# A change to a kernel

A Trainium2 kernel in Tile. Each change is traced through the code before it is run; then its result is given, and at the end why.

## The inputs

From the reference program:

~~~python
D_MODEL = 1024
BATCH = 1
SEQ = 2048
DEPTH = 1
HEAD_DIM = 64
A_HEADS = 6
A_WIDTH = A_HEADS * HEAD_DIM
GMLP_CHUNK = 128
POOL_WINDOWS = (2, 4, 8, 16)
B_GROUPS = len(POOL_WINDOWS)
B_GROUP_DIM = 64
B_WIDTH = B_GROUPS * B_GROUP_DIM
DILATED_CONFIGS = ((128, 1), (512, 4), (2048, 16))
C_HEADS_PER_GROUP = 2
C_GROUPS = len(DILATED_CONFIGS)
C_HEADS = C_GROUPS * C_HEADS_PER_GROUP
C_WIDTH = C_HEADS * HEAD_DIM
C_OUT_WIDTH = C_HEADS_PER_GROUP * HEAD_DIM
MIX_WIDTH = A_WIDTH + B_WIDTH + C_WIDTH
IN_WIDTH = 2 * A_WIDTH + B_WIDTH + 3 * C_WIDTH
OUT_WIDTH = A_WIDTH + B_WIDTH + C_OUT_WIDTH
N_BUCKETS = 32
MAX_DISTANCE = 1024
MEM_LEN = 256
X_HEADS = 4
X_HEAD_DIM = D_MODEL // X_HEADS
D_FF = 128 * ((8 * D_MODEL // 3 + 127) // 128)
CONV_WIDTH = 3
EPS = 1e-6
NEG_INF = -1e30
kernel_name = "hybrid_gmlp_pool_dilated_encoder"
~~~

The reference program's inputs, by name, type and shape:

~~~text
x: float32 [1, 2048, 1024]
mem: float32 [1, 256, 1024]
rel_table: float32 [32, 6]
mem_norm_g: float32 [1024]
norm_mix_g: float32 [1, 1024]
w_in: float32 [1, 1024, 2176]
b_in: float32 [1, 2176]
gmlp_v_g: float32 [1, 6, 64]
gmlp_w_s: float32 [1, 6, 128, 128]
gmlp_b_s: float32 [1, 6, 128]
pool_w: float32 [1, 4, 64, 64]
pool_b: float32 [1, 4, 64]
pool_scale: float32 [1, 256]
w_out: float32 [1, 768, 1024]
b_out: float32 [1, 1024]
norm_mem_g: float32 [1, 1024]
xattn_w_q: float32 [1, 1024, 1024]
xattn_w_kv: float32 [1, 1024, 2048]
xattn_w_o: float32 [1, 1024, 1024]
xattn_b_o: float32 [1, 1024]
norm_ffn_g: float32 [1, 1024]
ffn_w_up: float32 [1, 1024, 5632]
ffn_b_up: float32 [1, 5632]
ffn_conv_w: float32 [1, 3, 5632]
ffn_conv_b: float32 [1, 5632]
ffn_w_down: float32 [1, 2816, 1024]
ffn_b_down: float32 [1, 1024]
final_norm_g: float32 [1024]
~~~

## The kernel

This version passes the check below. Parts that the changes do not touch are left out, as marked.

~~~python
import math
from contextlib import ExitStack
import numpy as np
import concourse.bass as bass
import concourse.tile as tile
from concourse import mybir
from concourse.masks import make_identity
F32 = mybir.dt.float32
F32R = mybir.dt.float32r
I32 = mybir.dt.int32
AF = mybir.ActivationFunctionType
ALU = mybir.AluOpType
AX = mybir.AxisListType
PSUM = bass.MemoryType.PSUM
DRAM = bass.MemoryType.DRAM
P = 128
S = 2048
D = 1024
KD = D // P
NS = S // P
FF = 2816
NF = FF // P
EPS = 1e-6
class Ctx:
# ... lines 25 to 29 left out
    def rsqrt(self, pool, ss, n, width, tag):
        nc = self.nc
        v = pool.tile([P, n], F32, name="rs_v", tag="rs_v" + tag)
        y = pool.tile([P, n], F32, name="rs_y", tag="rs_y" + tag)
        c = pool.tile([P, n], F32, name="rs_c", tag="rs_c" + tag)
        nc.vector.tensor_scalar(v, ss, 1.0 / width, EPS, op0=ALU.mult, op1=ALU.add)
        nc.vector.tensor_scalar(y.bitcast(I32), v.bitcast(I32), 1, None, op0=ALU.arith_shift_right)
        nc.vector.tensor_scalar(y.bitcast(I32), y.bitcast(I32), -1, 0x5F3759DF, op0=ALU.mult, op1=ALU.add)
        for _ in range(3):
            nc.vector.tensor_tensor(c, y, y, op=ALU.mult)
            nc.vector.scalar_tensor_tensor(c, c, -0.5, v, op0=ALU.mult, op1=ALU.mult)
            nc.vector.scalar_tensor_tensor(y, c, 1.5, y, op0=ALU.add, op1=ALU.mult)
        return y
    def split_w(self, pool, src, hi_tag, name, n, hi_eng="pool", lo_eng="dve"):
        nc = self.nc
        hi = pool.tile([P, n], F32R, name=name + "h", tag=hi_tag + "h")
        lo = pool.tile([P, n], F32R, name=name + "l", tag=hi_tag + "l")
        if hi_eng == "pool":
            nc.gpsimd.tensor_scalar(hi, src, 1.0, 1.0, op0=ALU.mult, op1=ALU.mult)
        else:
            nc.scalar.activation(hi, src, AF.Copy)
        eng = nc.vector if lo_eng == "dve" else nc.gpsimd
        eng.tensor_tensor(lo, src, hi.bitcast(F32), op=ALU.subtract)
        return hi, lo
    def mm3(self, out, a, b, start, stop):
        mm = self.nc.tensor.matmul
        mm(out, a[0], b[0], start=start, stop=False)
        mm(out, a[0], b[1], start=False, stop=False)
        mm(out, a[1], b[0], start=False, stop=stop)
    def norm_rows(self, xts, sq, small, width, tag):
        nc = self.nc
        n = len(xts)
        ss = small.tile([P, n], F32, name="ss", tag="ss" + tag)
        for j, xt in enumerate(xts):
            nc.scalar.activation(sq(), xt, AF.Square, accum_out=ss[:, j:j + 1])
        r = self.rsqrt(small, ss, n, width, tag)
        for j, xt in enumerate(xts):
            nc.gpsimd.tensor_scalar(xt, xt, r[:, j:j + 1], 1.0, op0=ALU.mult, op1=ALU.mult)
    def transpose_split(self, xts, widths, g, psum, ptag, hi, lo):
        nc = self.nc
        tot = sum(widths)
        for k in range(KD):
            pt = psum.tile([P, 512], F32, name="pt", tag=ptag)
            for j, xt in enumerate(xts):
                nc.tensor.transpose(pt[:, j * P:(j + 1) * P], xt[:, k * P:(k + 1) * P], self.ident)
            nc.scalar.activation(hi[:, k, :tot], pt[:, :tot], AF.Copy, scale=g[:, k:k + 1])
            nc.vector.scalar_tensor_tensor(lo[:, k, :tot], pt[:, :tot], g[:, k:k + 1],
                                           hi[:, k, :tot].bitcast(F32), op0=ALU.mult, op1=ALU.subtract)
def ffn(cx, x2, w_up, b_up, conv, w_down, b_down, gn, g_fin, out):
    tc, nc = cx.tc, cx.nc
    H = S // 2
# ... lines 81 to 97 stand in the diff
        gk = one.tile([P, KD], F32, name="gk")
        nc.sync.dma_start(gk, gn)
        carry = one.tile([P, 2 * NF, 4], F32, name="carry")
        cols = {0: [(0, 384), (384, 384), (768, 258)], 1: [(1026, 382), (1408, 384), (1792, 256)]}
        def load_w(pl, tag, src):
# ... lines 103 to 109 stand in the diff
                xt = stp.tile([P, D], F32, name="st", tag="st")
                nc.sync.dma_start(xt, x2[s * P:(s + 1) * P])
                xts.append(xt)
            m = len(xts)
            ss = sm.tile([P, 2, 4], F32, name="ss", tag="ss")
            for j, xt in enumerate(xts):
                for i in range(2):
                    nc.scalar.activation(tp.tile([P, 512], F32, name="sq", tag="t"), xt[:, i * 512:(i + 1) * 512],
                                         AF.Square, accum_out=ss[:, i, j:j + 1])
            st_ = sm.tile([P, 4], F32, name="st_", tag="st_")
            nc.vector.tensor_tensor(st_[:, :m], ss[:, 0, :m], ss[:, 1, :m], op=ALU.add)
# ... lines 121 to 131 stand in the diff
                nc.scalar.activation(hi[:, k, :n], sl, AF.Copy, scale=gk[:, k:k + 1])
                nc.vector.scalar_tensor_tensor(lo[:, k, :n], sl, gk[:, k:k + 1], hi[:, k, :n].bitcast(F32),
                                               op0=ALU.mult, op1=ALU.subtract)
            return hi, lo
        def up_tile(half, f, hts):
            wh, wl = load_w(wup, "wu", w_up[f])
            u = up.tile([P, H + 4], F32, name="u", tag="u")
            if half == 0:
                nc.gpsimd.memset(u[:, 0:1], 0.0)
            else:
                nc.gpsimd.tensor_copy(u[:, 0:3], carry[:, f, 0:3])
                nc.gpsimd.memset(u[:, H + 1:H + 2], 0.0)
            pos = 1 if half == 0 else 3
            for (c0, n), (hh, hl) in zip(cols[half], hts):
                pu = psu.tile([P, 512], F32, name="pu", tag="pu")
                for k in range(KD):
                    a = (wh[:, k * P:(k + 1) * P], wl[:, k * P:(k + 1) * P])
                    cx.mm3(pu[:, :n], a, (hh[:, k, :n], hl[:, k, :n]), k == 0, k == KD - 1)
                nc.scalar.activation(u[:, pos:pos + n], pu[:, :n], AF.Identity, bias=vec[:, 0, f:f + 1])
# ... lines 151 to 163 left out
        def act_tile(half, f, hts):
            gt = up_tile(half, f, hts)
            for t in gt:
                nc.scalar.activation(t, t, AF.Silu)
            vt = up_tile(half, f + NF, hts)
            ah = actp.tile([P, H], F32R, name="ah", tag="ah")
            al = actp.tile([P, H], F32R, name="al", tag="al")
            for i in range(2):
                sl = slice(i * 512, (i + 1) * 512)
                nc.vector.tensor_tensor(gt[i], gt[i], vt[i], op=ALU.mult)
                nc.scalar.activation(ah[:, sl], gt[i], AF.Copy)
                nc.vector.tensor_tensor(al[:, sl], gt[i], ah[:, sl].bitcast(F32), op=ALU.subtract)
            return ah, al
        def down(acc, acts, wds):
            for s in range(8):
                for d in range(2):
                    pd = psd.tile([P, 512], F32, name="pd", tag="pd")
                    for i, (a, w) in enumerate(zip(acts, wds)):
                        sl = slice(s * P, (s + 1) * P)
                        dl = slice(d * 512, (d + 1) * 512)
# ... lines 184 to 211 stand in the diff
                                         AF.Square, accum_out=ss[:, i:i + 1])
                nc.vector.tensor_tensor(ss[:, 2:3], ss[:, 0:1], ss[:, 1:2], op=ALU.add)
# ... lines 214 to 220 stand in the diff
    with ExitStack() as es:
        pool = lambda name, bufs, **k: es.enter_context(tc.tile_pool(name=name, bufs=bufs, **k))
        one = pool("a_one", 1)
        hp = pool("a_h", 2)
# ... lines 225 to 268 stand in the diff
            for k in range(KD):
                sl = slice(k * P, (k + 1) * P)
                cx.mm3(pz, (wh[:, sl], wl[:, sl]), (ht[0][:, k], ht[1][:, k]), k == 0, k == KD - 1)
            z = evp.tile([P, 512], F32, name="zt", tag="zt")
            nc.scalar.activation(z, pz, AF.Identity, bias=bt[:, b:b + 1])
            nc.scalar.dma_start(zt[b, :, c * 512:(c + 1) * 512], z)
        def za(c, ht):
            u = vp.tile([P, 4, AH, 64], F32, name="u", tag="u")
            v = vp.tile([P, 4, AH, 64], F32, name="v", tag="v")
            for j in range(4):
                for i, t in ((1, v), (0, u)):
                    pz = ps.tile([P, 512], F32, name="pz", tag="pz")
                    for k in range(KD):
                        sl = slice(j * P, (j + 1) * P)
                        cx.mm3(pz[:, :AW], (ht[0][:, k, sl], ht[1][:, k, sl]),
                               tuple(w[:, k % 2, :] for w in wa[i][k // 2]), k == 0, k == KD - 1)
                    tj = t[:, j].rearrange("p h e -> p (h e)")
                    nc.vector.tensor_tensor(tj, pz[:, :AW], ba[:, i * AW:(i + 1) * AW], op=ALU.add)
                    nc.scalar.activation(tj, tj, AF.Gelu_apprx_tanh)
            sq = vp.tile([P, 4, AH, 64], F32, name="vsq", tag="vl")
            nc.gpsimd.tensor_tensor(sq, v, v, op=ALU.mult)
            ss = sm.tile([P, 4, AH], F32, name="vss", tag="vss")
# ... lines 291 to 293 left out
            nc.vector.tensor_tensor(v, v, r4.unsqueeze(3).to_broadcast([P, 4, AH, 64]), op=ALU.mult)
            nc.gpsimd.tensor_tensor(v, v, vg.rearrange("p (h e) -> p h e", h=AH).unsqueeze(1)
                                    .to_broadcast([P, 4, AH, 64]), op=ALU.mult)
            vh = vp.tile([P, 4, AH, 64], F32R, name="vh", tag="vh")
            vl = vp.tile([P, 4, AH, 64], F32R, name="vl", tag="vl")
            nc.scalar.activation(vh, v, AF.Copy)
            nc.vector.tensor_tensor(vl, v, vh.bitcast(F32), op=ALU.subtract)
            return u, vh, vl
        def gate(c, u, vh, vl):
            for h in range(AH):
                pg = pst.tile([P, 512], F32, name="pt", tag="pt")
                p4 = pg[:, :256].rearrange("p (n e) -> p n e", n=4)
                sl = slice(h * P, (h + 1) * P)
                cx.mm3(p4, (ws[0][:, sl], ws[1][:, sl]), (vh[:, :, h], vl[:, :, h]), True, True)
                nc.vector.scalar_tensor_tensor(u[:, :, h], p4, bs[:, h:h + 1], u[:, :, h], op0=ALU.add, op1=ALU.mult)
            for i in range(3):
                pt = pst.tile([P, 512], F32, name="pt", tag="pt")
                for j in range(4):
                    uj = u[:, j].rearrange("p h e -> p (h e)")
                    nc.tensor.transpose(pt[:, j * P:(j + 1) * P], uj[:, i * P:(i + 1) * P], cx.ident)
# ... lines 314 to 327 stand in the diff
        nc.sync.dma_start(vg, v_g.to_broadcast([P, AW]))
# ... lines 329 to 334 stand in the diff
            for b in range(11):
                t_block(c, b, ht)
                if b == 1 and c < 3:
# ... lines 338 to 369 stand in the diff
        pool = lambda name, bufs, **k: es.enter_context(tc.tile_pool(name=name, bufs=bufs, **k))
        one = pool("m_one", 1)
# ... lines 372 to 382 stand in the diff
        psp = pool("m_psp", 2, space=PSUM)
        pso = pool("m_pso", 2, space=PSUM)
        psk = pool("m_psk", 2, space=PSUM)
        BW = 2560
        og = {g: dr.tile([S, 132], F32, name=f"og{g}") for g in (1, 2)}
        def group(g):
            d = DIL[g]
            L = S // d
            pad = 0 if d == 16 else 64
            LP = L + 2 * pad
            nkt = 1 if d == 16 else 2
            W = nkt * P
            nt = LP // P
            nb = L // P
            def stage(b, pd, dup):
                t = big.tile([P, BW], F32, name="big", tag="big")
                n = (L + 2 * pd) * d
                if pd:
                    nc.gpsimd.memset(t[:, :pd * d], 0.0)
                    nc.gpsimd.memset(t[:, n - pd * d:n], 0.0)
# ... lines 403 to 408 left out
            q, kh, kl = [], [], []
            for a in range(2):
                s = stage(5 + g, pad, a)
                h = qk.tile([P, d, LP], F32R, name=f"kh{a}", tag=f"kh{a}")
                lo = qk.tile([P, d, LP], F32R, name=f"kl{a}", tag=f"kl{a}")
# ... lines 414 to 427 left out
            for i0 in range(0, n, 4):
# ... lines 429 to 433 left out
                nc.scalar.activation(vh[:, i0:i0 + m], pt[:, :m], AF.Copy)
                nc.vector.tensor_tensor(vl[:, i0:i0 + m], pt[:, :m], vh[:, i0:i0 + m].bitcast(F32), op=ALU.subtract)
            mid = qk.tile([P, 2, 256], F32, name="mid", tag="mid")
            for a in range(2):
                off = 192 - pad
                src = tt[g, a, off:off + P * (WB - 1)].rearrange("(q w) -> q w", w=WB - 1)
                nc.sync.dma_start(mid[:, a, :W], src[:, :W])
            masks = [mid, mid, mid]
            if pad:
                for i, sl in ((0, slice(0, 64)), (2, slice(192, 256))):
                    m = qk.tile([P, 2, 256], F32, name=f"mk{i}", tag=f"mk{i}")
                    nc.gpsimd.tensor_copy(m, mid)
                    nc.gpsimd.memset(m[:, :, sl], -1e30)
                    masks[i] = m
            def block(r, b, oe):
                mk = masks[0 if b == 0 else 2 if b == nb - 1 else 1]
                pl = psl.tile([P, 2, 256], F32, name="pl", tag="pl")
                qs = slice(b * P, (b + 1) * P)
                ks = slice(b * P, b * P + W)
# ... lines 453 to 465 stand in the diff
                    for t in range(nkt):
                        nc.tensor.transpose(pt[:, a * nkt + t], lg[:, a, t * P:(t + 1) * P], cx.ident)
                n2 = 2 * nkt
                ph = wk.tile([P, 4, P], F32R, name="ph", tag="ph")
                pl_ = wk.tile([P, 4, P], F32R, name="pl_", tag="pl_")
                nc.scalar.activation(ph[:, :n2], pt[:, :n2], AF.Copy)
                nc.vector.tensor_tensor(pl_[:, :n2], pt[:, :n2], ph[:, :n2].bitcast(F32), op=ALU.subtract)
                po = pso.tile([P, P], F32, name="po", tag="po")
                for a in range(2):
                    es_ = slice(a * 64, (a + 1) * 64)
                    for t in range(nkt):
                        i = a * nkt + t
                        vi = r * nt + b + t
                        cx.mm3(po[:, es_], (ph[:, i], pl_[:, i]), (vh[:, vi, es_], vl[:, vi, es_]),
                               t == 0, t == nkt - 1)
                nc.scalar.activation(oe[:, 0:128], po, AF.Copy)
            return block
        def attention():
            for g in (2, 1):
                blk = group(g)
                d = DIL[g]
                ogv = og[g].rearrange("(l d) c -> d l c", d=d)
                for r in range(d):
                    for b in range(S // d // P):
                        oe = ox.tile([P, 132], F32, name="oe", tag="oe", bufs=4)
                        blk(r, b, oe)
                        nc.scalar.dma_start(ogv[r, b * P:(b + 1) * P, :], oe)
            blk = group(0)
            for c in range(4):
                e = [ox.tile([P, 4, 132], F32, name=f"e{g}", tag=f"e{g}", bufs=2 if g == 0 else 1) for g in range(3)]
                for g in (1, 2):
                    nc.sync.dma_start(e[g], og[g][c * 512:(c + 1) * 512, :].rearrange("(n p) c -> p n c", p=P))
# ... lines 498 to 508 stand in the diff
                    nc.vector.tensor_tensor(wd[:, g], e[g][:, :, 130:132], dm[:, g], op=ALU.mult)
                nc.vector.tensor_tensor(wd[:, 0], wd[:, 0], wd[:, 1], op=ALU.add)
                nc.vector.tensor_tensor(wd[:, 0], wd[:, 0], wd[:, 2], op=ALU.add)
                nc.vector.reciprocal(wd[:, 1], wd[:, 0])
                for g in range(3):
                    nc.vector.tensor_tensor(dm[:, g], dm[:, g], wd[:, 1], op=ALU.mult)
                y = [t[:, :, :128].rearrange("p n (a e) -> p n a e", a=2) for t in e]
                for g in range(3):
                    eng = nc.gpsimd if g == 1 else nc.vector
                    eng.tensor_tensor(y[g], y[g], dm[:, g].unsqueeze(3).to_broadcast([P, 4, 2, 64]), op=ALU.mult)
                nc.vector.tensor_tensor(y[0], y[0], y[2], op=ALU.add)
                nc.vector.tensor_tensor(y[0], y[0], y[1], op=ALU.add)
                pt = psp.tile([P, 4, P], F32, name="pt", tag="pt")
                for j in range(4):
                    nc.tensor.transpose(pt[:, j], e[0][:, j, :128], cx.ident)
                yo = wk.tile([P, 512], F32, name="yo", tag="yo", bufs=1)
                nc.scalar.activation(yo, pt.rearrange("p a e -> p (a e)"), AF.Copy)
                nc.scalar.dma_start(yt[5, :, c * 512:(c + 1) * 512], yo)
        def pooling(i):
# ... lines 528 to 531 left out
            wh, wl = cx.split_w(pp, bw, "pw", "pw", P)
# ... lines 533 to 538 left out
            for c in range(4):
# ... lines 540 to 550 left out
                for step in range(2 + 2 * i):
                    lo, hi = ((1, 0), (1, 1), (2, 2), (4, 4))[step]
                    v0, v1 = v0 + lo, v1 - hi
                    last = step == 1 + 2 * i
# ... lines 555 to 562 left out
                if c == 0:
                    nc.vector.tensor_tensor(sv[:, 0:8], sv[:, 0:8], vec[:, 4:12], op=ALU.mult)
                if c == 3:
                    nc.vector.tensor_tensor(sv[:, 504:], sv[:, 504:], vec[:, 12:20], op=ALU.mult)
                nc.vector.scalar_tensor_tensor(sv, sv, vec[:, 2:3], z[:, M:M + 512], op0=ALU.mult, op1=ALU.subtract)
                h, l = cx.split_w(pp, sv, "pzs", "pzs", 512)
                pt = psk.tile([P, 512], F32, name="pp", tag="pk")
                cx.mm3(pt, (wh, wl), (h, l), True, True)
                yo = wk.tile([P, 512], F32, name="yp", tag="ev", bufs=2)
                nc.vector.tensor_scalar(yo, pt, vec[:, 0:1], vec[:, 1:2], op0=ALU.add, op1=ALU.mult)
                nc.scalar.dma_start(yt[3 + i, :, c0:c0 + 512], yo)
        attention()
        pooling(0)
        pooling(1)
        def load_w(src):
            t = st.tile([P, D], F32, name="st", tag="st")
            nc.sync.dma_start(t, src)
            return cx.split_w(kwp, t, "kw", "kw", D)
        gk = one.tile([P, KD], F32, name="gk")
        nc.sync.dma_start(gk, gm)
# ... lines 583 to 595 stand in the diff
        ml = kvp.tile([P, KD, 256], F32R, name="ml")
        for k in range(KD):
            pt = psk.tile([P, 512], F32, name="pt", tag="pk")
            for j, mt in enumerate(mts):
                nc.tensor.transpose(pt[:, j * P:(j + 1) * P], mt[:, k * P:(k + 1) * P], cx.ident)
            nc.scalar.activation(mh[:, k], pt[:, :256], AF.Copy, scale=gk[:, k:k + 1])
# ... lines 602 to 618 stand in the diff
                        pt = psk.tile([P, 512], F32, name="pt", tag="pk")
# ... lines 620 to 628 stand in the diff
                                                 scale=gq[:, 2 * dp + j:2 * dp + j + 1])
                        nc.scalar.dma_start(a_d[2 * dp * P:(2 * dp + 2) * P, h * 256:(h + 1) * 256]
                                            .rearrange("(a p) m -> p a m", p=P), ev)
                else:
                    for mb in range(2):
# ... lines 634 to 643 stand in the diff
                            nc.scalar.activation(evf, pt, AF.Copy)
                            r0 = h * 256 + mb * P
                            nc.scalar.dma_start(vo_d[r0:r0 + P, hs], evf)
def shape_constants():
    dl = np.arange(WB) - 192
    onehot = np.zeros((3, 32, WB), np.float32)
    for g, d in enumerate(DIL):
        rel = dl * d
        ret = (rel > 0).astype(np.int32) * 16
        n = np.abs(rel)
        large = 8 + (np.log(np.maximum(n, 1) / 8) / math.log(1024 / 8) * 8).astype(np.int32)
        b = ret + np.where(n < 8, n, np.minimum(large, 15))
        onehot[g, b, np.arange(WB)] = (np.abs(dl) <= 64)
    mrow = np.where(np.abs(dl) <= 64, 0.0, -1e30).astype(np.float32)[None]
    edge = np.ones((P, 2, 16), np.float32)
    invw = np.ones((P, 2), np.float32)
    for gi, w in enumerate((2, 4, 8, 16)):
# ... lines 661 to 667 left out
def mix_out_xattn(cx, x, yt, w_out, b_out, a_d, vo_d, b_o, x1_d, x2_d):
    tc, nc = cx.tc, cx.nc
    with ExitStack() as es:
        pool = lambda name, bufs, **k: es.enter_context(tc.tile_pool(name=name, bufs=bufs, **k))
        res = pool("c_res", 1)
        st = pool("c_st", 2)
        sm = pool("c_s", 4)
        def load_w(pl, tag, src, **k):
            t = st.tile([P, D], F32, name="st", tag="st")
            nc.sync.dma_start(t, src)
            return cx.split_w(pl, t, tag, tag, D, **k)
        with ExitStack() as ea:
# ... lines 680 to 687 left out
            for s in range(NS):
                sl = slice(s * P, (s + 1) * P)
# ... lines 690 to 695 left out
                xt = yp.tile([P, D], F32, name="xt", tag="xt")
                nc.sync.dma_start(xt, x[sl])
                nc.gpsimd.tensor_tensor(xt, xt, bo, op=ALU.add)
                for h in range(2):
                    hs = slice(h * 512, (h + 1) * 512)
                    pt = ps.tile([P, 512], F32, name="pt", tag="pt")
# ... lines 702 to 710 left out
        xp = pool("c_x", 3)
        wk = pool("c_w", 2)
        ps = pool("c_ps", 2, space=PSUM)
        pst = pool("c_pst", 2, space=PSUM)
# ... lines 715 to 717 left out
        def evac(src, hi, lo, half):
            hs = slice(4 * half, 4 * half + 4)
# ... lines 720 to 723 left out
                pt = pst.tile([P, 4, P], F32, name="pt", tag="pt")
# ... lines 725 to 728 left out
        def head(s):
            sl = slice(s * P, (s + 1) * P)
            xt = xp.tile([P, D], F32, name="x1", tag="x1")
# ... lines 732 to 735 left out
            ss = sm.tile([P, 1], F32, name="ss", tag="ss")
# ... lines 737 to 740 left out
            pl = ps.tile([P, 4, 256], F32, name="pl", tag="pl")
            plf = pl.rearrange("p h m -> p (h m)")
            for h in range(2):
                hs = slice(h * 512, (h + 1) * 512)
                for k in range(KD):
                    cx.mm3(plf[:, hs], (hh[:, k], hl[:, k]), (am[k][0][:, hs], am[k][1][:, hs]), k == 0, k == KD - 1)
            mx = sm.tile([P, 4], F32, name="mx", tag="mx")
            for h in range(2):
                nc.vector.tensor_reduce(mx[:, 2 * h:2 * h + 2], pl[:, 2 * h:2 * h + 2], axis=AX.X, op=ALU.max)
            nm = sm.tile([P, 4], F32, name="nm", tag="nm")
            nc.vector.tensor_scalar(nm, mx, r, -1.0, op0=ALU.mult, op1=ALU.mult)
            dn = sm.tile([P, 4], F32, name="dn", tag="dn")
            for h in range(4):
                nc.scalar.activation(p[:, h], pl[:, h], AF.Exp, bias=nm[:, h:h + 1], scale=r,
                                     accum_out=dn[:, h:h + 1])
            rd = sm.tile([P, 4], F32, name="rd", tag="rd")
# ... lines 757 to 761 left out
        def tail(s, xt, p):
            sl = slice(s * P, (s + 1) * P)
# ... lines 764 to 766 left out
            for h in range(2):
                hs = slice(h * 512, (h + 1) * 512)
                po = psv.tile([P, 512], F32, name="po", tag="po")
                for k in range(KD):
                    cx.mm3(po, (ph[:, k], pl_[:, k]), (vm[k][0][:, hs], vm[k][1][:, hs]), k == 0, k == KD - 1)
                nc.vector.tensor_tensor(xt[:, hs], xt[:, hs], po, op=ALU.add)
            nc.scalar.dma_start(x2_d[sl], xt)
        prev = None
        for s in range(NS):
            cur = head(s)
            if prev:
                tail(s - 1, *prev)
            prev = cur
        tail(NS - 1, *prev)
def body(tc, x, gmix, w_t, b_t, w_a, b_a, v_g, w_s, b_s, rel, oh, mrow, pw, pb, psc, edge, invw, mem, gm, w_kv, w_qt,
         w_o, gmem, w_out, b_out, b_o, w_up, b_up, conv, w_down, b_down, gffn, gfin, out):
    with tc.tile_pool(name="const", bufs=1) as const, tc.tile_pool(name="scratch", bufs=1, space=DRAM) as dr:
        cx = Ctx(tc, const)
        tt = dr.tile([3, 2, P * WB + P], F32, name="tt")
        zt = dr.tile([11, P, S], F32, name="zt")
        yt = dr.tile([6, P, S], F32, name="yt")
        a_d = dr.tile([D, D], F32, name="a_d")
# ... lines 789 to 796 stand in the diff
def _layout(i):
    col = lambda v: v.reshape(-1, P).T
    blk = lambda w: w.reshape(KD, P, -1, P).transpose(2, 1, 0, 3).reshape(-1, P, D)
    w_in, b_in = i["w_in"][0], i["b_in"][0]
    onehot, mrow, edge, invw = shape_constants()
    f = dict(
        x=i["x"][0], gmix=col(i["norm_mix_g"][0]),
        w_t=blk(w_in[:, 768:]), b_t=col(b_in[768:]),
        w_a=w_in[:, :768].reshape(KD, P, 2, 384).transpose(2, 1, 0, 3).reshape(2, P, KD * 384), b_a=b_in[None, :768],
        v_g=i["gmlp_v_g"].reshape(1, 384), w_s=i["gmlp_w_s"][0].transpose(2, 0, 1).reshape(P, 768),
        b_s=i["gmlp_b_s"][0].T,
        rel=i["rel_table"], oh=onehot, mrow=mrow,
        pw=i["pool_w"][0], pb=i["pool_b"].reshape(2, P).T, psc=i["pool_scale"].reshape(2, P).T,
        edge=edge, invw=invw,
        mem=i["mem"][0], gm=col(i["mem_norm_g"]), w_kv=blk(i["xattn_w_kv"][0]), w_qt=i["xattn_w_q"][0].T,
        w_o=i["xattn_w_o"][0], gmem=col(i["norm_mem_g"][0]),
        w_out=i["w_out"][0], b_out=i["b_out"], b_o=i["xattn_b_o"],
        w_up=blk(i["ffn_w_up"][0]), b_up=i["ffn_b_up"][0].reshape(1, 2 * NF, P).transpose(2, 0, 1),
        conv=np.concatenate([i["ffn_conv_w"][0], i["ffn_conv_b"]]).reshape(4, 2 * NF, P).transpose(2, 0, 1),
        w_down=i["ffn_w_down"][0], b_down=i["ffn_b_down"], gffn=col(i["norm_ffn_g"][0]),
# ... lines 817 to 819 left out
def kernel(**inputs):
# ... lines 821 to 824 left out
    for name, a in _layout({k: np.asarray(v) for k, v in inputs.items()}).items():
        a = np.ascontiguousarray(a)
        arrays[f"in_{name}_dram"] = a
        args.append(nc.dram_tensor(f"in_{name}_dram", a.shape, mybir.dt.from_np(a.dtype), kind="ExternalInput").ap())
    args.append(nc.dram_tensor("out_0_dram", (1, S, D), F32, kind="ExternalOutput").ap()[0])
# ... lines 830 to 833 left out
~~~

## The check

Each version is built for the chip and then run in the instruction-level simulator with its race detector on. The run must end, and the outputs must be finite and agree with the reference within bounds. A version can fail by a data race, a semaphore race, a deadlock, NaN or inf, wrong values, a read of memory that it has not written, or a refusal by the build. The simulator fills memory that was never written with NaN and refuses most reads of bytes that still belong to an earlier tile. Tile gives a tile its slot at its first write; tiles of one tag take their slots in the order in which the code first writes them, while other ready work may be reordered; a deadlock over slots is found when the kernel is built.

## Change 1, to the kernel above

~~~diff
--- before.py
+++ after.py
@@ -81,17 +81,19 @@
     with ExitStack() as es:
         pool = lambda name, bufs, **k: es.enter_context(tc.tile_pool(name=name, bufs=bufs, **k))
         one = pool("f_one", 1)
-        hp = pool("f_h", 3)
         stp = pool("f_st", 3)
         wup = pool("f_wu", 3)
+        hp = pool("f_h", 1)
         wdp = pool("f_wd", 3)
         actp = pool("f_act", 3)
         accp = pool("f_acc", 8)
         up = pool("f_u", 2)
         tp = pool("f_t", 4)
         sm = pool("f_s", 2)
-        psu = pool("f_psu", 4, space=PSUM)
-        psd = pool("f_psd", 4, space=PSUM)
+        fin = pool("f_fin", 2)
+        psu = pool("f_psu", 3, space=PSUM)
+        psd = pool("f_psd", 3, space=PSUM)
+        pst = pool("f_pst", 2, space=PSUM)
         vec = one.tile([P, 5, 2 * NF], F32, name="vec")
         nc.sync.dma_start(vec[:, 0:1], b_up)
         nc.sync.dma_start(vec[:, 1:5], conv)
@@ -103,7 +105,7 @@
             st = stp.tile([P, D], F32, name="st", tag="st")
             nc.sync.dma_start(st, src)
             return cx.split_w(pl, st, tag, tag, D)
-        def prep_cols(start, n):
+        def prep_cols(i, start, n):
             s0, s1 = start // P, (start + n + P - 1) // P
             xts = []
             for s in range(s0, s1):
@@ -121,11 +123,12 @@
             r = cx.rsqrt(sm, st_[:, :m], m, D, f"{m}")
             for j, xt in enumerate(xts):
                 nc.gpsimd.tensor_scalar(xt, xt, r[:, j:j + 1], 1.0, op0=ALU.mult, op1=ALU.mult)
-            hi = hp.tile([P, KD, 384], F32R, name="hth", tag="hth")
-            lo = hp.tile([P, KD, 384], F32R, name="htl", tag="htl")
+            w = 258 if i == 2 else 384
+            hi = hp.tile([P, KD, w], F32R, name=f"hth{i}", tag=f"hth{i}")
+            lo = hp.tile([P, KD, w], F32R, name=f"htl{i}", tag=f"htl{i}")
             off = start - s0 * P
             for k in range(KD):
-                pt = psd.tile([P, 512], F32, name="pt", tag="pd")
+                pt = pst.tile([P, 512], F32, name="pt", tag="pt")
                 for j, xt in enumerate(xts):
                     nc.tensor.transpose(pt[:, j * P:(j + 1) * P], xt[:, k * P:(k + 1) * P], cx.ident)
                 sl = pt[:, off:off + n]
@@ -184,28 +187,21 @@
                         cx.mm3(pd, (a[0][:, sl], a[1][:, sl]), (w[0][:, dl], w[1][:, dl]),
                                i == 0, i == len(acts) - 1)
                     nc.vector.tensor_tensor(acc[s][:, dl], acc[s][:, dl], pd, op=ALU.add)
-        for half in range(2):
-            hts = [prep_cols(c, n) for c, n in cols[half]]
+        def load_acc(half):
+            bd = fin.tile([P, D], F32, name="bd", tag="fin")
+            nc.sync.dma_start(bd, b_down.to_broadcast([P, D]))
             acc = []
             for s in range(8):
                 a = accp.tile([P, D], F32, name="acc", tag="acc")
                 nc.sync.dma_start(a, x2[half * H + s * P:half * H + (s + 1) * P])
+                nc.gpsimd.tensor_tensor(a, a, bd, op=ALU.add)
                 acc.append(a)
-            pend = None
-            for g in range(0, NF, 2):
-                acts = [act_tile(half, g, hts)]
-                if pend:
-                    down(acc, *pend)
-                acts.append(act_tile(half, g + 1, hts))
-                pend = (acts, [load_w(wdp, "wd", w_down[f * P:(f + 1) * P]) for f in (g, g + 1)])
-            down(acc, *pend)
-            bd = stp.tile([P, D], F32, name="st", tag="st")
-            nc.sync.dma_start(bd, b_down.to_broadcast([P, D]))
-            gf = stp.tile([P, D], F32, name="st", tag="st")
+            return acc
+        def final(half, acc):
+            gf = fin.tile([P, D], F32, name="gf", tag="fin")
             nc.sync.dma_start(gf, g_fin.to_broadcast([P, D]))
             for s in range(8):
                 a = acc[s]
-                nc.gpsimd.tensor_tensor(a, a, bd, op=ALU.add)
                 ss = sm.tile([P, 4], F32, name="fs", tag="fs")
                 for i in range(2):
                     nc.scalar.activation(tp.tile([P, 512], F32, name="sq", tag="t"), a[:, i * 512:(i + 1) * 512],
@@ -214,7 +210,25 @@
                 r = cx.rsqrt(sm, ss[:, 2:3], 1, D, "f")
                 nc.vector.scalar_tensor_tensor(a, a, r, gf, op0=ALU.mult, op1=ALU.mult)
                 nc.sync.dma_start(out[half * H + s * P:half * H + (s + 1) * P], a)
-def mix_in(cx, x, gn, w_t, b_t, w_a, b_a, v_g, w_s, b_s, zt, yt):
+        hts = [prep_cols(i, c, n) for i, (c, n) in enumerate(cols[0])]
+        for half in range(2):
+            acc = None
+            pend = None
+            for g in range(0, NF, 2):
+                acts = [act_tile(half, g, hts)]
+                if acc is None:
+                    acc = load_acc(half)
+                if pend:
+                    down(acc, *pend)
+                acts.append(act_tile(half, g + 1, hts))
+                pend = (acts, [load_w(wdp, "wd", w_down[f * P:(f + 1) * P]) for f in (g, g + 1)])
+            if half == 0:
+                hts = [prep_cols(i, c, n) for i, (c, n) in enumerate(cols[1])]
+            down(acc, *pend)
+            final(half, acc)
+DIL = (1, 4, 16)
+WB = 384
+def mix_in(cx, x, gn, w_t, b_t, w_a, b_a, v_g, w_s, b_s, rel, onehot, mrow, tt, zt, yt):
     tc, nc = cx.tc, cx.nc
     AH = 6
     AW = 384
@@ -225,44 +239,53 @@
         stp = pool("a_st", 3)
         xp = pool("a_x", 4)
         wtp = pool("a_wt", 3)
-        evp = pool("a_ev", 3)
+        evp = pool("a_ev", 2)
+        sqp = pool("a_sq", 1)
         vp = pool("a_v", 1)
         sm = pool("a_s", 2)
         ps = pool("a_ps", 5, space=PSUM)
         pst = pool("a_pst", 3, space=PSUM)
+        dr = pool("a_dr", 1, space=DRAM)
         gk = one.tile([P, KD], F32, name="gk")
         nc.sync.dma_start(gk, gn)
-        def load_w(pl, tag, src, n=D):
+        def load_w(pl, tag, src, n=D, **k):
             st = stp.tile([P, D], F32, name="st", tag="st")
             nc.sync.dma_start(st[:, :n], src)
-            return cx.split_w(pl, st[:, :n], tag, tag, n)
-        def prep(c):
-            xts = []
+            return cx.split_w(pl, st[:, :n], tag, tag, n, **k)
+        def prep_load(c, j, xts):
+            xt = xp.tile([P, D], F32, name="xt", tag="xt")
+            nc.sync.dma_start(xt, x[(4 * c + j) * P:(4 * c + j + 1) * P])
+            xts.append(xt)
+        def prep_tiles():
+            return (hp.tile([P, KD, 512], F32R, name="hth", tag="hth"), hp.tile([P, KD, 512], F32R, name="htl", tag="htl"))
+        def prep_group(xts, j0, ht):
+            hi, lo = ht
+            m = len(xts)
             ss = sm.tile([P, 2, 4], F32, name="ss", tag="ss")
-            for j in range(4):
-                xt = xp.tile([P, D], F32, name="xt", tag="xt")
-                s = 4 * c + j
-                nc.sync.dma_start(xt, x[s * P:(s + 1) * P])
-                xts.append(xt)
             for j, xt in enumerate(xts):
                 for i in range(2):
-                    nc.scalar.activation(evp.tile([P, 512], F32, name="sq", tag="zt"), xt[:, i * 512:(i + 1) * 512],
+                    nc.scalar.activation(sqp.tile([P, 512], F32, name="sq", tag="sq"), xt[:, i * 512:(i + 1) * 512],
                                          AF.Square, accum_out=ss[:, i, j:j + 1])
             s4 = sm.tile([P, 4], F32, name="s4", tag="s4")
-            nc.vector.tensor_tensor(s4, ss[:, 0], ss[:, 1], op=ALU.add)
-            r = cx.rsqrt(sm, s4, 4, D, "p")
+            nc.vector.tensor_tensor(s4[:, :m], ss[:, 0, :m], ss[:, 1, :m], op=ALU.add)
+            r = cx.rsqrt(sm, s4[:, :m], m, D, "p")
             for j, xt in enumerate(xts):
                 nc.gpsimd.tensor_scalar(xt, xt, r[:, j:j + 1], 1.0, op0=ALU.mult, op1=ALU.mult)
-            hi = hp.tile([P, KD, 512], F32R, name="hth", tag="hth")
-            lo = hp.tile([P, KD, 512], F32R, name="htl", tag="htl")
+            cs = slice(j0 * P, (j0 + m) * P)
             for k in range(KD):
                 pt = pst.tile([P, 512], F32, name="pt", tag="pt")
                 for j, xt in enumerate(xts):
                     nc.tensor.transpose(pt[:, j * P:(j + 1) * P], xt[:, k * P:(k + 1) * P], cx.ident)
-                nc.scalar.activation(hi[:, k], pt, AF.Copy, scale=gk[:, k:k + 1])
-                nc.vector.scalar_tensor_tensor(lo[:, k], pt, gk[:, k:k + 1], hi[:, k].bitcast(F32),
+                nc.scalar.activation(hi[:, k, cs], pt[:, :m * P], AF.Copy, scale=gk[:, k:k + 1])
+                nc.vector.scalar_tensor_tensor(lo[:, k, cs], pt[:, :m * P], gk[:, k:k + 1], hi[:, k, cs].bitcast(F32),
                                                op0=ALU.mult, op1=ALU.subtract)
-            return hi, lo
+        def prep(c):
+            xts = []
+            for j in range(4):
+                prep_load(c, j, xts)
+            ht = prep_tiles()
+            prep_group(xts, 0, ht)
+            return ht
         def t_block(c, b, ht):
             wh, wl = load_w(wtp, "wt", w_t[b])
             pz = ps.tile([P, 512], F32, name="pz", tag="pz")
@@ -314,14 +337,27 @@
                 y = evp.tile([P, 512], F32, name="yt", tag="zt")
                 nc.scalar.activation(y, pt, AF.Copy)
                 nc.scalar.dma_start(yt[i, :, c * 512:(c + 1) * 512], y)
-        ht = prep(0)
+        ht = prep_tiles()
+        xts = []
         wa = [[], []]
-        for i in (1, 0):
-            for q in range(4):
-                wa[i].append(tuple(t.rearrange("p (k c) -> p k c", k=2)
-                                   for t in load_w(one, f"wa{i}{q}", w_a[i, :, q * 768:(q + 1) * 768], 768)))
+        def load_wa(i, q, **k):
+            wa[i].append(tuple(t.rearrange("p (k c) -> p k c", k=2)
+                               for t in load_w(one, f"wa{i}{q}", w_a[i, :, q * 768:(q + 1) * 768], 768, **k)))
+        prep_load(0, 0, xts)
+        load_wa(1, 0, hi_eng="act")
+        load_wa(1, 1, hi_eng="act")
+        prep_load(0, 1, xts)
+        prep_group(xts[:1], 0, ht)
+        load_wa(1, 2)
+        load_wa(1, 3)
         ba = one.tile([P, 2 * AW], F32, name="ba")
         nc.sync.dma_start(ba, b_a.to_broadcast([P, 2 * AW]))
+        prep_load(0, 2, xts)
+        prep_load(0, 3, xts)
+        prep_group(xts[1:2], 1, ht)
+        for q in range(4):
+            load_wa(0, q, hi_eng=("act", "pool")[q % 2])
+        prep_group(xts[2:], 2, ht)
         bt = one.tile([P, 11], F32, name="bt")
         nc.sync.dma_start(bt, b_t)
         vg = one.tile([P, AW], F32, name="vg")
@@ -329,6 +365,22 @@
         bs = one.tile([P, AH], F32, name="bs")
         nc.sync.dma_start(bs, b_s)
         ws = load_w(one, "ws", w_s, AH * P)
+        def bias_rows():
+            rt = sm.tile([32, 6], F32, name="rt", bufs=1)
+            nc.sync.dma_start(rt, rel)
+            for g in range(3):
+                oh = evp.tile([32, WB], F32, name="oh", tag="zt")
+                nc.sync.dma_start(oh, onehot[g])
+                pr = pst.tile([2, WB], F32, name="pr", tag="pt")
+                nc.tensor.matmul(pr, rt[:, 2 * g:2 * g + 2], oh, start=True, stop=True)
+                mr = evp.tile([2, WB], F32, name="mr", tag="zt")
+                nc.sync.dma_start(mr, mrow.to_broadcast([2, WB]))
+                nc.vector.tensor_tensor(mr, pr, mr, op=ALU.add)
+                rd = dr.tile([2, WB], F32, name=f"rd{g}")
+                nc.scalar.dma_start(rd, mr)
+                for a in range(2):
+                    nc.scalar.dma_start(tt[g, a, :P * WB].rearrange("(q w) -> q w", w=WB),
+                                        rd[a:a + 1, :].to_broadcast([P, WB]))
         for c in range(4):
             g = za(c, ht)
             nxt = None
@@ -338,32 +390,9 @@
                     nxt = prep(c + 1)
                 if b == 2:
                     gate(c, *g)
+                if b == 6 and c == 1:
+                    bias_rows()
             ht = nxt
-DIL = (1, 4, 16)
-WB = 384
-def bias_tiles(cx, rel, onehot, mrow, tt):
-    tc, nc = cx.tc, cx.nc
-    with ExitStack() as es:
-        p = es.enter_context(tc.tile_pool(name="b_s", bufs=1))
-        pd = es.enter_context(tc.tile_pool(name="b_d", bufs=1, space=DRAM))
-        pp = es.enter_context(tc.tile_pool(name="b_p", bufs=1, space=PSUM))
-        rt = p.tile([32, 6], F32, name="rt")
-        nc.sync.dma_start(rt, rel)
-        mr = p.tile([2, WB], F32, name="mr")
-        nc.sync.dma_start(mr, mrow.to_broadcast([2, WB]))
-        for g in range(3):
-            oh = p.tile([32, WB], F32, name="oh")
-            nc.sync.dma_start(oh, onehot[g])
-            pr = pp.tile([2, WB], F32, name="pr")
-            nc.tensor.matmul(pr, rt[:, 2 * g:2 * g + 2], oh, start=True, stop=True)
-            row = p.tile([2, WB], F32, name="row")
-            nc.vector.tensor_tensor(row, pr, mr, op=ALU.add)
-            rd = pd.tile([2, WB], F32, name=f"rd{g}")
-            nc.sync.dma_start(rd, row)
-            for a in range(2):
-                t = p.tile([P, WB], F32, name="t")
-                nc.sync.dma_start(t, rd[a:a + 1, :].to_broadcast([P, WB]))
-                nc.sync.dma_start(tt[g, a, :P * WB].rearrange("(q w) -> q w", w=WB), t)
 def mixer(cx, zt, yt, tt, pw, pb, psc, edge, invw, mem, gm, w_kv, w_qt, w_o, gx, a_d, vo_d):
     tc, nc = cx.tc, cx.nc
     with ExitStack() as es:
@@ -372,11 +401,12 @@
         big = pool("m_big", 2)
         qk = pool("m_qk", 1)
         wk = pool("m_wk", 2)
+        lgp = pool("m_lg", 3)
         ox = pool("m_ox", 1)
         sm = pool("m_sm", 4)
-        st = pool("m_st", 2)
+        st = pool("m_st", 3)
         kvp = pool("m_kv", 1)
-        kwp = pool("m_kw", 2)
+        kwp = pool("m_kw", 3)
         pp = pool("m_pp", 1)
         dr = pool("m_dr", 1, space=DRAM)
         psl = pool("m_psl", 2, space=PSUM)
@@ -453,13 +483,13 @@
                 for a in range(2):
                     nc.tensor.matmul(pl[:, a, :W], q[a][:, r, qs], kh[a][:, r, ks], start=True, stop=False)
                     nc.tensor.matmul(pl[:, a, :W], q[a][:, r, qs], kl[a][:, r, ks], start=False, stop=True)
-                lg = wk.tile([P, 2, 256], F32, name="lg", tag="lg")
-                nc.vector.tensor_tensor(lg[:, :, :W], pl[:, :, :W], mk[:, :, :W], op=ALU.add)
-                nc.vector.tensor_reduce(oe[:, 128:130], lg[:, :, :W], axis=AX.X, op=ALU.max)
-                nm = sm.tile([P, 2], F32, name="nm", tag="nm")
-                nc.vector.tensor_scalar(nm, oe[:, 128:130], -1.0, None, op0=ALU.mult)
+                lg = lgp.tile([P, 2, 256], F32, name="lg", tag="lg")
                 for a in range(2):
-                    nc.scalar.activation(lg[:, a, :W], lg[:, a, :W], AF.Exp, bias=nm[:, a:a + 1],
+                    nc.vector.tensor_tensor_reduce(out=lg[:, a, :W], in0=pl[:, a, :W], in1=mk[:, a, :W], scale=-1.0,
+                                                   scalar=3e38, op0=ALU.add, op1=ALU.min,
+                                                   accum_out=oe[:, 128 + a:129 + a])
+                for a in range(2):
+                    nc.scalar.activation(lg[:, a, :W], lg[:, a, :W], AF.Exp, scale=-1.0, bias=oe[:, 128 + a:129 + a],
                                          accum_out=oe[:, 130 + a:131 + a])
                 pt = psp.tile([P, 4, P], F32, name="pt", tag="pt")
                 for a in range(2):
@@ -498,11 +528,11 @@
                 for j in range(4):
                     blk(0, 4 * c + j, e[0][:, j])
                 mx = sm.tile([P, 4, 2], F32, name="mx", tag="mx")
-                nc.vector.tensor_tensor(mx, e[0][:, :, 128:130], e[1][:, :, 128:130], op=ALU.max)
-                nc.vector.tensor_tensor(mx, mx, e[2][:, :, 128:130], op=ALU.max)
+                nc.vector.tensor_tensor(mx, e[0][:, :, 128:130], e[1][:, :, 128:130], op=ALU.min)
+                nc.vector.tensor_tensor(mx, mx, e[2][:, :, 128:130], op=ALU.min)
                 dm = sm.tile([P, 3, 4, 2], F32, name="dm", tag="dm")
                 for g in range(3):
-                    nc.vector.tensor_tensor(dm[:, g], e[g][:, :, 128:130], mx, op=ALU.subtract)
+                    nc.vector.tensor_tensor(dm[:, g], mx, e[g][:, :, 128:130], op=ALU.subtract)
                 nc.scalar.activation(dm, dm, AF.Exp)
                 wd = sm.tile([P, 3, 4, 2], F32, name="wd", tag="wd")
                 for g in range(3):
@@ -583,13 +613,17 @@
         gq = one.tile([P, KD], F32, name="gq")
         nc.sync.dma_start(gq, gx)
         mts = []
-        ss = sm.tile([P, 2], F32, name="mss", tag="mss")
+        ss = sm.tile([P, 2, 2], F32, name="mss", tag="mss")
+        s2 = sm.tile([P, 2], F32, name="ms2", tag="ms2")
         for j in range(2):
             mt = st.tile([P, D], F32, name="st", tag="st")
             nc.sync.dma_start(mt, mem[j * P:(j + 1) * P])
-            nc.scalar.activation(kvp.tile([P, D], F32, name="sq", tag="sq"), mt, AF.Square, accum_out=ss[:, j:j + 1])
+            for i in range(2):
+                nc.scalar.activation(wk.tile([P, 512], F32, name="sq", tag="ev"), mt[:, i * 512:(i + 1) * 512], AF.Square,
+                                     accum_out=ss[:, i, j:j + 1])
             mts.append(mt)
-        rr = cx.rsqrt(sm, ss, 2, D, "m")
+        nc.vector.tensor_tensor(s2, ss[:, 0], ss[:, 1], op=ALU.add)
+        rr = cx.rsqrt(sm, s2, 2, D, "m")
         for j, mt in enumerate(mts):
             nc.gpsimd.tensor_scalar(mt, mt, rr[:, j:j + 1], 1.0, op0=ALU.mult, op1=ALU.mult)
         mh = kvp.tile([P, KD, 256], F32R, name="mh")
@@ -602,17 +636,17 @@
             nc.vector.scalar_tensor_tensor(ml[:, k], pt[:, :256], gk[:, k:k + 1], mh[:, k].bitcast(F32),
                                            op0=ALU.mult, op1=ALU.subtract)
         for kind in range(2):
-            kh = kvp.tile([P, KD, 256], F32R, name="kvh", tag="kvh")
-            kl = kvp.tile([P, KD, 256], F32R, name="kvl", tag="kvl")
-            for e in range(8):
-                wh, wl = load_w(w_kv[kind * 8 + e])
-                pt = psk.tile([P, 512], F32, name="pt", tag="pk")
-                for k in range(KD):
-                    sl = slice(k * P, (k + 1) * P)
-                    cx.mm3(pt[:, :256], (wh[:, sl], wl[:, sl]), (mh[:, k], ml[:, k]), k == 0, k == KD - 1)
-                nc.scalar.activation(kh[:, e], pt[:, :256], AF.Copy)
-                nc.vector.tensor_tensor(kl[:, e], pt[:, :256], kh[:, e].bitcast(F32), op=ALU.subtract)
             for h in range(4):
+                kh = kvp.tile([P, 2, 256], F32R, name="kvh", tag="kvh", bufs=2)
+                kl = kvp.tile([P, 2, 256], F32R, name="kvl", tag="kvl", bufs=2)
+                for e in range(2):
+                    wh, wl = load_w(w_kv[kind * 8 + 2 * h + e])
+                    pt = psk.tile([P, 512], F32, name="pt", tag="pk")
+                    for k in range(KD):
+                        sl = slice(k * P, (k + 1) * P)
+                        cx.mm3(pt[:, :256], (wh[:, sl], wl[:, sl]), (mh[:, k], ml[:, k]), k == 0, k == KD - 1)
+                    nc.scalar.activation(kh[:, e], pt[:, :256], AF.Copy)
+                    nc.vector.tensor_tensor(kl[:, e], pt[:, :256], kh[:, e].bitcast(F32), op=ALU.subtract)
                 ws = [load_w((w_qt if kind == 0 else w_o)[(2 * h + i) * P:(2 * h + i + 1) * P, :]) for i in range(2)]
                 if kind == 0:
                     for dp in range(4):
@@ -620,9 +654,8 @@
                         for j in range(2):
                             sl = slice((2 * dp + j) * P, (2 * dp + j + 1) * P)
                             for i in range(2):
-                                e = 2 * h + i
                                 cx.mm3(pt[:, j * 256:(j + 1) * 256], (ws[i][0][:, sl], ws[i][1][:, sl]),
-                                       (kh[:, e], kl[:, e]), i == 0, i == 1)
+                                       (kh[:, i], kl[:, i]), i == 0, i == 1)
                         ev = wk.tile([P, 2, 256], F32, name="ev", tag="ev", bufs=2)
                         for j in range(2):
                             nc.scalar.activation(ev[:, j], pt[:, j * 256:(j + 1) * 256], AF.Copy,
@@ -634,10 +667,9 @@
                         for hf in range(2):
                             pt = psk.tile([P, 512], F32, name="pt", tag="pk")
                             for i in range(2):
-                                e = 2 * h + i
                                 ms = slice(mb * P, (mb + 1) * P)
                                 hs = slice(hf * 512, (hf + 1) * 512)
-                                cx.mm3(pt, (kh[:, e, ms], kl[:, e, ms]), (ws[i][0][:, hs], ws[i][1][:, hs]),
+                                cx.mm3(pt, (kh[:, i, ms], kl[:, i, ms]), (ws[i][0][:, hs], ws[i][1][:, hs]),
                                        i == 0, i == 1)
                             ev = wk.tile([P, 2, 256], F32, name="ev", tag="ev", bufs=2)
                             evf = ev.rearrange("p a b -> p (a b)")
@@ -789,8 +821,7 @@
         vo_d = dr.tile([D, D], F32, name="vo_d")
         x1_d = dr.tile([S, D], F32, name="x1_d")
         x2_d = dr.tile([S, D], F32, name="x2_d")
-        bias_tiles(cx, rel, oh, mrow, tt)
-        mix_in(cx, x, gmix, w_t, b_t, w_a, b_a, v_g, w_s, b_s, zt, yt)
+        mix_in(cx, x, gmix, w_t, b_t, w_a, b_a, v_g, w_s, b_s, rel, oh, mrow, tt, zt, yt)
         mixer(cx, zt, yt, tt, pw, pb, psc, edge, invw, mem, gm, w_kv, w_qt, w_o, gmem, a_d, vo_d)
         mix_out_xattn(cx, x, yt, w_out, b_out, a_d, vo_d, b_o, x1_d, x2_d)
         ffn(cx, x2_d, w_up, b_up, conv, w_down, b_down, gffn, gfin, out)
~~~

### Trace

1. Hunks in order.
- ffn pools: `f_h` 3→1 buf, new `f_fin` (2); PSUM `psu` 3, `psd` 3, `pst` 2.
- `prep_cols(i,…)`: tags `hth{i}`/`htl{i}`, width 258 for i==2; transposes use `pst`.
- `load_acc`/`final`: `bd`, `gf` on tag "fin"; half-1 prep is traced before the last `down` of half 0.
- mix_in: `evp` 2, `sqp` 1, DRAM `a_dr`; `prep_group` with m = 1, 1, 2, 4; interleaved `wa` loads.
- `bias_rows` replaces `bias_tiles`; tags "zt" and "pt"; broadcast DRAM→DRAM DMA into `tt`.
- mixer pools: `lgp` 3, `st` 3, `kwp` 3.
- `block`: `tensor_tensor_reduce` reading PSUM `pl`; negated maximum in `oe[:,128:130]`.
- Merge: min and a swapped subtract.
- Memory norm: `sq` on tag "ev" of `wk`, new `s2`.
- K/V per head, `[P,2,256]`, bufs=2.
- `body` call.

2. ffn PSUM: 3+3+2 one-bank slots = 8 banks. It fits exactly.

3. ffn SBUF per partition. Old `hp`: 3×2×12288 = 73728 B. New: 2×(12288+12288+8256) = 65664 B. `fin` adds 2×4096 = 8192 B. The net growth is 128 B.
Other pools, as tile bytes before padding: `stp` 12288, `wup` 24576, `wdp` 24576, `actp` 24576, `accp` 32768, `up` 2×4112 = 8224, `tp` 8192, `vec` 880, `carry` 704, `gk` 32. With `hp` and `fin` the sum is 210672 B.
`sm` holds small tags at 2 bufs: ss, st_, fs and three rsqrt tags each for m = 3, 2, 4 and "f", 15 tags. At 32 B each that is 960 B, giving 211632 B. A 128-column fp32 identity adds 512 B: 212144 B. Lines 25 to 29 and 151 to 163 are left out. The Trainium skill, "SBUF — State Buffer", gives about 208 KiB usable. About 650 B remain on the printed lines, at that padding, against 128 B of growth. It fits, narrowly.

4. Do the narrow `hth2` tiles hold their data? i==2 has n = 258 (half 0) and n = 256 (half 1), both ≤ 258. For (768,258): s0=6, s1=9, off=0. For (1026,382): s0=8, s1=11, off=2, and 2+382 = 384 = 3 transposed tiles. For (1792,256): m=2. Reads are `hh[:, k, :n]`, inside what was written.

5. Does the single `hth{i}` slot deadlock at the half boundary? The half-1 tile waits for the half-0 tile's last reader, the matmuls of `act_tile(0, 21)`. These are traced earlier and need nothing from half 1. Tag "st" (3 slots): the two `w_down` staging tiles of g=20 are released by their `split_w`. That split needs "wd" slots: with 3 slots, w18 and w19 are freed by `down`, traced inside g=20 before the loads. The three `xt` then hold all 3 slots until the transposes finish. Those need `pst` slots, freed by `hi`/`lo` writes, which wait only on the release above. No cycle forms.

6. Tag "fin": order bd0, gf0, bd1, gf1. bd1 takes bd0's slot, free after eight adds. gf1 needs gf0, freed in `final(0)`. `acc` of half 1 (8 slots) waits for the `out` DMAs of `final(0)`, traced earlier. Adding `bd` before the down sums rather than after changes only rounding. NF = 22, so g runs 0..20 and g+1 ≤ 21.

7. mix_in prologue. `xp` has 4 slots for xt0..xt3. `prep_group(xts[:1],0)` writes columns 0:128, `xts[1:2]` at j0=1 writes 128:256, `xts[2:]` at j0=2 writes 256:512; all of `ht` is covered before `za`. `ss[:, i, :m]` is read only where written, and `pt[:, :m*P]` likewise. The rsqrt tag "p" now has n = 1, 1, 2, 4, sized to the largest. `wa[1]` and `wa[0]` are each appended q = 0..3. `hi_eng="act"` is an existing branch of `split_w`: ScalarE Copy into F32R, the form already used for `vh`. In-loop `prep`: the previous four `xt` were released by their own transposes. Space: `evp` −2048 B, `sqp` +2048 B, `rt` one small slot.

8. `bias_rows` at c=1, b=6, tag "zt" with 2 slots. g=0: `oh` slot A, read by the matmul; `mr` slot B, DMA-written, updated in place from `pr`, read by the DMA to `rd0`. g=1: `oh` needs A, free after the matmul; `mr` needs B, free after that DMA. No more than two are held. `pr` [2,384] fp32 is 1536 B, one bank, with `start=True`. `tensor_tensor(mr, pr, mr)` has one PSUM input. `mr` is reloaded per g, so the in-place add does not accumulate. The Trainium skill, "DMA: Bandwidth & Descriptors", lets a source repeat as a broadcast; the destination rows of 384 are disjoint. `tt` is first read in `mixer`: the furthest index is 192+128×383 = 49216, beyond P×WB = 49152, but the last element actually read is 192+127×383+127 = 48960 (W=128) or 128+48641+255 = 49024. Both lie in the written range.

9. Fused mask and reduce. The arguments read as out = (pl+mk)×(−1), accum = min over out seeded with 3e38. Then `oe[128+a]` = −max. Masked entries give +1e30, finite. The Exp computes exp(−1×out + (−max)) = exp(logit − max); masked entries give 0. `oe[:,128:132]` and `oe[:,0:128]` are all written before the DMA. Operands: one PSUM input, one SBUF input, SBUF outputs, on VectorE. Each `accum_out` has its own column. The DVE neighbours are the second reduce and the `pl_` subtract; Tile orders the Exp after the accumulator write. The Trainium skill does not say how this builder applies `scale` and `scalar`; the reading rests on the argument names.

10. Merge: n_g = −max_g. `mx` = min n_g = −max over groups. `dm` = mx − n_g = max_g − max_all ≤ 0, the old quantity. With maxima 2, 5, 3: mx = −5, dm = −3, 0, −2.

11. Tag "ev" in `wk`: `yp` and `ev` pass `bufs=2`; the new `sq` takes the pool's 2. All are 2048 B. `sq` has no reader and is released at once. Both `mt` stay in 2 of 3 "st" slots until the transposes; the loop's `load_w` follows.

12. Mixer space: `lg` −4096+6144, `st` +4096, `kwp` +8192, kv 16384→8192, `sq` −4096, `ms2` small. Net about +2 KiB. Shapes in the left-out lines prevent a total.

13. K/V loop. h=0 loads `w_kv[kind*8+0..1]`; h=3, kind=1 loads indices 14 and 15. `kh[:, i]` equals the old `kh[:, 2h+i]`. Tag "kw" (3 slots): e0, e1, ws0 fill them; ws1 needs e0, freed after its matmuls. The next head's e0 needs old e1, already free, and its e1 needs ws0, freed by this head's products, which depend on nothing later. Tag "pk" tiles are each evacuated before reuse.

14. No fault is certain. The possible ones rank as follows: a refusal for SBUF space (ffn within about 1 KiB, mixer +2 KiB) or for the reduce's arguments, then wrong values if `scale` acts differently. The riskiest new access is the `accum_out=oe[:, 128 + a:129 + a]` used as bias; `scale=-1.0, bias=oe[:, 128 + a:129 + a]` and the swapped `dm` subtract make the signs agree. The forecast is a pass.

Verdict before the run: it passes the check (chance of passing: 66 in 100).

### Result

The version deadlocked.

~~~text
DeadlockException: Deadlock detected!
Tile u_10984 (needed by I-10985, InstMemset from kernel.py::143) is waiting for a slot of tag 'u' (without tag= or offset=, a tile's tag is its name) of pool 'f_u' (bufs=2); all of that tag's slots are held by u_10758, u_10855.
Tile st_10663 (needed by I-10664, InstDMACopy from kernel.py::113) is waiting for a slot of tag 'st' (without tag= or offset=, a tile's tag is its name) of pool 'f_st' (bufs=3); all of that tag's slots are held by st_10574, st_10576, st_10578.
Tile acc_17358 (needed by I-17359, InstDMACopy from kernel.py::196) is waiting for a slot of tag 'acc' (without tag= or offset=, a tile's tag is its name) of pool 'f_acc' (bufs=8); all of that tag's slots are held by acc_10954, acc_10957, acc_10960, acc_10963, acc_10966, acc_10969, acc_10972, acc_10975.
Tile gf_23122 (needed by I-23123, InstDMACopy from kernel.py::202) is waiting for a slot of tag 'fin' of pool 'f_fin' (bufs=2); all of that tag's slots are held by bd_17356, gf_16970.
Tile pt_10627 (needed by I-10628, InstMatmult from kernel.py::133) is waiting for a slot of tag 'pt' (without tag= or offset=, a tile's tag is its name) of pool 'f_pst' (bufs=2); all of that tag's slots are held by pt_10615, pt_10621.
Tile hth1_10613 (needed by I-10619, InstActivation from kernel.py::135) is waiting for a slot of tag 'hth1' (without tag= or offset=, a tile's tag is its name) of pool 'f_h' (bufs=1); all of that tag's slots are held by hth1_10524.
If the tiles on a line above must be live at the same time, raise bufs= for their tag or give some of them another tag.
  line 861, in kernel: with tile.TileContext(nc) as tc:
~~~

## Trying a fix

The message says `hth1_10613` waits for the one slot of `hth1`, held by `hth1_10524`. Both numbers precede `u_10758` and `acc_10954`, so both tiles belong to the prep of half 0. In `prep_cols(i, start, n)` the square loop `for i in range(2)` overwrites the new parameter, leaving `i` at 1. All three calls therefore ask for `hth1` and `htl1`, and `w` is always 384. Pool `f_h` has one buffer, while `hts` keeps all three pairs until the up matmuls. The second call stops there; its transposes then fill `pt`, its three rows hold `st`, and the other waits follow. The repair must keep the column index distinct from the loop index. Renaming the parameter does so without more buffers. No other printed loop overwrites a parameter that is read afterwards.

~~~diff
--- before.py
+++ after.py
@@ -106,5 +106,5 @@
             nc.sync.dma_start(st, src)
             return cx.split_w(pl, st, tag, tag, D)
-        def prep_cols(i, start, n):
+        def prep_cols(ci, start, n):
             s0, s1 = start // P, (start + n + P - 1) // P
             xts = []
@@ -124,7 +124,7 @@
             for j, xt in enumerate(xts):
                 nc.gpsimd.tensor_scalar(xt, xt, r[:, j:j + 1], 1.0, op0=ALU.mult, op1=ALU.mult)
-            w = 258 if i == 2 else 384
-            hi = hp.tile([P, KD, w], F32R, name=f"hth{i}", tag=f"hth{i}")
-            lo = hp.tile([P, KD, w], F32R, name=f"htl{i}", tag=f"htl{i}")
+            w = 258 if ci == 2 else 384
+            hi = hp.tile([P, KD, w], F32R, name=f"hth{ci}", tag=f"hth{ci}")
+            lo = hp.tile([P, KD, w], F32R, name=f"htl{ci}", tag=f"htl{ci}")
             off = start - s0 * P
             for k in range(KD):
~~~

The calls now use three tags, so each pair of half 0 has its own slot, and each pair of half 1 waits only for matmuls traced earlier. The narrow tile holds 258 or 256 columns. The risk is space: `f_h` grows from 24576 to 65664 bytes per partition, bringing the printed ffn total to about 212000 of about 212800. The values of the fused reduce are also still untested. Both look sound on the printed lines, so a pass is likely. Chance of passing: 82 in 100.

The patched version passed the check.

The run confirms that renaming the parameter cures the fault, and that the space and the fused reduce named as risks pass this check; the patched version was not run on a chip. It adds no ordering and gives up no part of the change: one slot per tag and the 258-column tile stay. The printed code shows no other place to mend.

## Why change 1 failed

A Python `for` target is an ordinary local name of the function, so a loop rebinds a parameter of that name, and an f-string takes the value current where it is evaluated. This is a fact of the language and the code. Before the change the same inner loop was harmless: `prep_cols` had no `i` argument, and the fixed tags "hth"/"htl" had 3 slots for the three tiles of a half.

On a chip. The build stops while the instructions are being ordered, so no program exists and nothing reaches a chip.

The trace in hindsight. Step 1 recorded "tags `hth{i}`/`htl{i}`, width 258 for i==2" and took `i` for the caller's index. No step evaluated the name after the printed squares loop, between the signature and the tags.

Step 5 asked "Does the single `hth{i}` slot deadlock at the half boundary?" It assumed three distinct tags and tested only half 1 against half 0, although `zip(cols[half], hts)` needs the three tiles of half 0 together.

Step 4's premise of narrow `hth2` tiles is false for the failing version, though its offsets and bounds hold: every tile there is 384 wide. Step 3's 65664 B describes the patched version. In the failing one `hp` takes 2×12288 = 24576 B, and the sum before `sm` is 169584 B, not 210672 B. The growth of 128 B is false too: 24576 + 8192 − 73728 is −40960 B.

Step 3 also counts rsqrt tags for m = 4, but the six entries of `cols` give only m = 3 and m = 2, so the listed `sm` tags number 12, not 15. The space refusal ranked first in step 14 was therefore not close for ffn in the failing version. Step 5's "No cycle forms" and step 14's "No fault is certain" are false: the shared tag makes the deadlock certain from the printed lines.

To carry over. When a change adds a parameter that builds a pool tag or a shape, search the unchanged body of the function for any loop or assignment that rebinds that name before its use, and evaluate the tag string where it is used. Then count the tiles live at once under the resulting tag against `bufs`.
